# A change to a kernel

A Trainium2 kernel in raw Bass. Each change is traced through the code before it is run; then its result is given, and at the end why.

## The inputs

From the reference program:

~~~python
D_MODEL = 1024
BATCH = 1
SEQ = 512
DEPTH = 1
HEAD_DIM = 64
NA_HEADS = 8
NB_HEADS = 8
NB_KV_HEADS = 2
GRID_W = 64
NA_KH_MAX = 8
NA_KW = 16
WIN = 128
BLOCK = 128
ROPE_THETA = 10000.0
D_FF = 2816
EPS = 1e-6
WIDTH_A = NA_HEADS * HEAD_DIM
WIDTH_BQ = NB_HEADS * HEAD_DIM
WIDTH_BKV = NB_KV_HEADS * HEAD_DIM
D_IN = 3 * WIDTH_A + WIDTH_BQ + 2 * WIDTH_BKV + 2 * D_MODEL
SPLITS = (WIDTH_A, 2 * WIDTH_A, 3 * WIDTH_A,
          3 * WIDTH_A + WIDTH_BQ,
          3 * WIDTH_A + WIDTH_BQ + WIDTH_BKV,
          3 * WIDTH_A + WIDTH_BQ + 2 * WIDTH_BKV,
          3 * WIDTH_A + WIDTH_BQ + 2 * WIDTH_BKV + D_MODEL)
DEPTH_2 = 2
N_MIXERS = 2
CONV_K = 4
M_INNER = 2 * D_MODEL
M_HEADS = 4
M_DV = M_INNER // M_HEADS
M_DK = M_DV // 2
M_CHUNK = 64
R_WIDTH = 3 * D_MODEL // 2
R_BLOCKS = 8
R_BS = R_WIDTH // R_BLOCKS
LRU_C = 8.0
N_A = (DEPTH_2 + 1) // 2
N_B = DEPTH_2 // 2
_drawn_inputs = setup_inputs
def setup_inputs(seed=0):
    out = dict(first_inputs(seed))
    for name, value in second_inputs(seed + 1).items():
        if name != "x":
            out[name + "_2"] = value
    return out
def setup_inputs(seed=0):
    import zlib
    import numpy as np
    out = dict(_drawn_inputs(seed))
    spreads = {}
    factors = {'ffn1_norm': 3.975,
     'mix_norm': 8.0,
     'na_rpb': 5.038,
     'sink_logit': 8.0,
     'ffn2_norm': 4.755,
     'm_conv_b_2': 3.162,
     'm_b_i_2': 64.0,
     'm_skip_2': 3.59,
     'r_b_a_2': 55.734,
     'r_b_x_2': 29.102,
     'm_norm_w_2': 3.101}
    for name, (base, spread) in spreads.items():
        noise = np.random.default_rng([zlib.crc32(name.encode()), seed]).standard_normal(out[name].shape)
        drawn = base * np.exp(spread * noise) if base else spread * noise
        out[name] = __import__('jax').numpy.asarray(drawn.astype(out[name].dtype))
    for name, factor in factors.items():
        out[name] = (out[name] * factor).astype(out[name].dtype)
    return out
~~~

## The kernel

This version passes the check below. Parts that the changes do not touch are left out, as marked.

~~~python
import math
from contextlib import ExitStack, contextmanager
import concourse.bass as bass
from concourse import mybir
F32 = mybir.dt.float32
F32R = mybir.dt.float32r
ACT = mybir.ActivationFunctionType
ALU = mybir.AluOpType
AX_X = mybir.AxisListType.X
P = 128
T = 512
D = 1024
DC = D // P
UB = 8
# ... lines 15 to 20 left out
M_HEADS = 4
M_DV = 512
M_DK = 256
# ... lines 24 to 26 left out
F_PLAIN = 6
N_SP = 8
# ... lines 29 to 128 left out
class Lin:
# ... lines 130 to 133 left out
    def v(self, scale=1):
        return self.c * scale if self.i is None else self.i * (self.m * scale) + self.c * scale
# ... lines 136 to 141 left out
class Steps:
    def __init__(self, engine, sem):
        self.engine, self.sem, self.at = engine, sem, Lin(0)
    def __call__(self, ins):
        ins.then_inc(self.sem, 1)
        self.at = self.at + 1
    def wait(self):
        self.engine.wait_ge(self.sem, self.at.v())
    @contextmanager
    def turns(self, i, n, per):
        start = self.at.c
        self.at = Lin(start, per, i)
        yield
# ... lines 155 to 164 stand in the diff
SP_SLOT = [(j + 2) % 4 for j in range(N_PROD - 1)] + [2]
SP_SLOT_FREE = [max([i for i in range(j) if SP_SLOT[i] == SP_SLOT[j]], default=None) for j in range(N_PROD)]
SP_LAST_IN = [max(j for j in range(N_PROD) if SP_SLOT[j] == k) for k in range(2)]
DOWN1_AFTER = SP_AT[1, 5]
DOWN1_SLOT_FREE = [max(j for j in range(DOWN1_AFTER + 1) if SP_SLOT[j] == k) for k in range(2)]
SP_BANKS = ((3, 4), (5, 6), (7, 2))
H1, H2 = slice(0, T // 2), slice(T // 2, T)
def build_program(nc, x_in, w_in, mat_in, vec_in, bias_in, rope_in, maskb_in, ident_in, causal_in, out):
    ctx = ExitStack()
    with ctx:
        def sb(name, shape, dt=F32, scope=ctx):
            return scope.enter_context(nc.sbuf_tensor(name, shape, dt))
        def sem(name):
            return ctx.enter_context(nc.semaphore(name))
# ... lines 179 to 192 left out
        w_raw = sb("w_raw", [P, 2, UB * P])
        w_hi = sb("w_hi", [P, 2, UB * P], F32R)
        w_lo = sb("w_lo", [P, 2, UB * P], F32R)
        u_hi = sb("u_hi", [P, DC, T], F32R)
        u_lo = sb("u_lo", [P, DC, T], F32R)
        with ExitStack() as s:
            hid_hi = sb("hid_hi", [P, 8, T], F32R, s)
# ... lines 200 to 208 stand in the diff
            with ExitStack() as s2:
                xs = sb("xs", [P, 4, UB * P], F32, s2)
                with ExitStack() as s3:
                    w_hi2 = sb("w_hi2", [P, 2, UB * P], F32R, s3)
                    w_lo2 = sb("w_lo2", [P, 2, UB * P], F32R, s3)
                with ExitStack() as s3:
                    uf = sb("uf", [P, DC, T], F32, s3)
                    with ExitStack() as s4:
                        gate = sb("gate", [P, T], F32, s4)
                        gate_act = sb("gate_act", [P, T], F32, s4)
                        up = sb("up", [P, T], F32, s4)
                        hid = sb("hid", [P, T], F32, s4)
                        sqb = sb("sqb", [P, 2, T], F32, s4)
                        sumsqb = sb("sumsqb", [P, T], F32, s4)
                    with ExitStack() as s4:
                        acc = sb("acc", [P, 2, 2, T], F32, s4)
                        part3 = sb("part3", [P, 2, T], F32, s4)
                        ga1 = sb("ga1", [P, T], F32, s4)
        with ExitStack() as s:
# ... lines 228 to 235 left out
            with ExitStack() as s2:
                v_win = sb("v_win", [P, 4, 2, T], F32, s2)
                bias = sb("bias", [P, 2, 2, 3 * 256], F32, s2)
                qk_b = sb("qk_b", [P, 5, T], F32, s2)
                v_b = sb("v_b", [P, 4, P], F32, s2)
                mask_b = sb("mask_b", [P, 3 * P], F32, s2)
                rstd_col = sb("rstd_col", [P, 4], F32, s2)
                row = sb("row", [P, 2, 8], F32, s2)
                with ExitStack() as s3:
                    rope = sb("rope", [P, 2, T], F32, s3)
                    swapped = sb("swapped", [P, 2, T], F32, s3)
                    rot_sin = sb("rot_sin", [P, T], F32, s3)
                    v_a = sb("v_a", [P, 4, T], F32, s3)
                with ExitStack() as s3:
                    prob = sb("prob", [P, 2, 2, 385], F32, s3)
                    rope_rest = sb("rope_rest", [P, 1020], F32, s3)
                    prob_t = sb("prob_t", [P, 2, 2, 384], F32, s3)
            with ExitStack() as s2:
                merged_hi = sb("merged_hi", [P, DC, T], F32R, s2)
                merged_lo = sb("merged_lo", [P, DC, T], F32R, s2)
                branch = sb("branch", [P, 2, T], F32, s2)
                merged = sb("merged", [P, 2, T], F32, s2)
        with ExitStack() as s:
# ... lines 259 to 264 left out
            with ExitStack() as s2:
                q_hi = sb("q_hi", [P, 2, T], F32R, s2)
                q_lo = sb("q_lo", [P, 2, T], F32R, s2)
                k_hi = sb("k_hi", [P, 2, T - P], F32R, s2)
                k_lo = sb("k_lo", [P, 2, T - P], F32R, s2)
                q_end = sb("q_end", [P, 2, P], F32, s2)
                k_end = sb("k_end", [P, 2, P], F32, s2)
                z_act = sb("z_act", [P, 4, T], F32, s2)
# ... lines 273 to 283 left out
            with ExitStack() as s2:
                g_rows = [sb(f"g_row{k}", [4, T], F32, s2) for k in range(10)]
# ... lines 286 to 314 left out
        bank = [banks[:, k, :] for k in range(8)]
# ... lines 316 to 339 left out
        u_lo_ready = sem("u_lo_ready")
        x_scaled = sem("x_scaled")
        gate_acted = sem("gate_acted")
        hid_ready = sem("hid_ready")
        hid_hi_ready = sem("hid_hi_ready")
# ... lines 345 to 354 stand in the diff
        c_ready = sem("c_ready")
        m_hi = sem("m_hi")
        m_lo = sem("m_lo")
        m_used = sem("m_used")
        uf_ready = sem("uf_ready")
        xs_sum = sem("xs_sum")
# ... lines 361 to 454 left out
        tokens_squared = sem("tokens_squared")
        tokens_summed = sem("tokens_summed")
        stored = sem("stored")
        block = ctx.enter_context(nc.Block())
        def slot_of(pair, pair2, j):
# ... lines 460 to 466 stand in the diff
            return t[:, k, :].rearrange("p (k t) -> p k t", k=4)
        def hids(f, p, k):
            return PER_F * f + F_PLAIN + 2 * p + k
        def pairs_split(f, p):
            return (F_PLAIN + N_SP) * f + F_PLAIN + p + 1
        PER_F = F_PLAIN + 2 * N_SP
        QUARTERS = ((0, H1), (1, H1), (1, H2))
        T1, T2, T3, T4 = range(4)
# ... lines 475 to 518 left out
        def _(pe):
# ... lines 520 to 595 left out
            def pair_product(f, j):
                k, p = SP_SEQ[j]
                q = N_SP * f + p
                o = bank[SP_BANKS[{2: 1, 5: 2, 3: 2}.get(k, 0)][p % 2]]
                pe.wait_ge(m_lo, N_PROD * f + j + 1)
                if j == 0:
                    pe.wait_ge(combo_lo, 7 * (f + 1))
                if k == 1 and p >= 2:
                    pe.wait_ge(gate_acted, hids(f, p - 2, 2))
# ... lines 605 to 618 left out
                for c in range(2):
                    for kk in range(4):
# ... lines 621 to 623 left out
                        else:
                            t = (T4, T1, T2, T3)[k - 4]
# ... lines 626 to 632 left out
            def down_columns(f, part, u0, g0):
                last = len(DOWN_PARTS[part]) - 1
                column_at = u0 + 2 * F_PLAIN + DC * part, g0 + 2 * F_PLAIN + DC * part
                def column(m, ks):
# ... lines 637 to 640 left out
                    for k in ks:
                        if m == 0 and part == 0:
                            pe.wait_ge(hid_lo_ready, (F_PLAIN + N_SP) * f + k + 1)
# ... lines 644 to 1125 left out
        def _(act):
# ... lines 1127 to 1133 left out
            def norm_chunk(q, m, nu, gcol):
                act.wait_ge(sq_added, m.v() + 9 * q if m.i is not None else 9 * q + m.c)
                if nu is not None:
                    col = vecs[:, bass.ds(m.v() + gcol, 1)] if m.i is not None else vecs[:, gcol + m.c:gcol + m.c + 1]
                    nc.scalar.activation(at_chunk(u_hi, m), at_chunk(x, m), ACT.Copy, scale=col).then_inc(u_hi_ready, 1)
# ... lines 1139 to 1144 left out
            def norm_rms(q):
                act.wait_ge(stat_ready, q + 1)
                nc.scalar.activation(rms[:, :], stat[:, :], ACT.Sqrt, bias=eps[:, 0:1], scale=1.0 / D).then_inc(rms_ready, 1)
            def double_chunk(m):
                act.wait_ge(sq_added, 27 + m.v(2))
                nc.scalar.activation(at_chunk(u_hi, m), at_chunk(x, m), ACT.Copy, scale=gg[:, bass.ds(m.v(), 1)]).then_inc(u_hi_ready, 1)
                nc.scalar.activation(sq[:, m.slot:m.slot + 1, :], at_chunk(x, m), ACT.Square, scale=EPS ** 0.5).then_inc(sq_ready, 1)
                nc.scalar.activation(sqb[:, m.slot:m.slot + 1, :], at_chunk(x, m), ACT.Square,
                                     scale=vecs[:, bass.ds(m.v() + V_FINAL, 1)]).then_inc(sq_ready, 1)
            def ffn(f, q, q_next, nu_next, gcol, u0, g0):
                def gate_silu(i):
                    act.wait_ge(bank_read, g0 + 2 * i + 3)
                    nc.scalar.activation(gate_act[:, :], gate[:, :], ACT.Silu).then_inc(gate_acted, 1)
# ... lines 1158 to 1171 left out
                act.preload_act_table(ACT.Silu)
# ... lines 1173 to 1185 left out
                with act.Fori(3 if f == 0 else 1, F_PLAIN) as i:
# ... lines 1187 to 1189 left out
                    nc.scalar.activation(gate_act[:, :], gate[:, :], ACT.Silu).then_inc(gate_acted, 1)
# ... lines 1191 to 1200 left out
                            norm_chunk(q_next, Lin(e, 2, i), nu_next, gcol)
                        else:
                            double_chunk(Lin(e, 2, i))
            def pairs_high(f, u0):
                down = [u0 + 2 * F_PLAIN + DC * part for part in range(3)]
# ... lines 1206 to 1225 stand in the diff
                        act.wait_ge(m_used, N_PROD * f + SP_SLOT_FREE[j] + 1)
                    if j in (2, 3):
                        act.wait_ge(unit_used, down[0] + DC - 3 + j)
                    if j in (DOWN1_AFTER + 1, DOWN1_AFTER + 2):
                        act.wait_ge(unit_used, down[1] + DC - 2 + j - DOWN1_AFTER)
                    nc.scalar.activation(slot_of(w_hi, w_hi2, j), product_source(k, p), ACT.Copy).then_inc(m_hi, 1)
                def combo_high(k, order):
                    act.wait_ge(xs_sum, 4 * f + order)
                    nc.scalar.activation(xs_hi[:, k, :], xs[:, k, :], ACT.Copy).then_inc(combo_hi, 1)
# ... lines 1235 to 1239 left out
                def ran(k, p):
                    act.wait_ge(m_used, N_PROD * f + SP_AT[k, p] + 1)
                def snap_p1(p):
                    ran(1, p)
                    if p >= 2:
                        act.wait_ge(hid_lo_ready, pairs_split(f, p - 2))
                    nc.scalar.activation(acc[:, p % 2, 0, :], bank[SP_BANKS[0][p % 2]][:, :], ACT.Copy).then_inc(snapped, 1)
                def snap_p6(p):
                    ran(6, p)
                    if p >= 2:
                        act.wait_ge(hid_lo_ready, pairs_split(f, p - 2))
                    nc.scalar.activation(acc[:, p % 2, 1, :], bank[SP_BANKS[0][p % 2]][:, :], ACT.Copy).then_inc(snapped, 1)
                def snap_p7(p):
                    ran(7, p)
                    if p >= 2:
                        act.wait_ge(hid_ready, hids(f, p - 2, 2))
                    nc.scalar.activation(part3[:, p % 2, :], bank[SP_BANKS[0][p % 2]][:, :], ACT.Copy).then_inc(snapped, 1)
                def silu_first(p):
# ... lines 1258 to 1267 stand in the diff
                    nc.scalar.activation(hid_hi[:, c0:c0 + 2, :].rearrange("p c (h t) -> p h c t", h=2),
                                         acc[:, p % 2, :, :].rearrange("p h (c t) -> p h c t", c=2), ACT.Copy).then_inc(hid_hi_ready, 1)
                for m in range(DC - 2):
                    if m < 4:
                        combo_high((T1, T3, T2, T4)[m], m + 1)
# ... lines 1273 to 1275 left out
                for j in range(4):
                    mat_high(j)
                snap_p1(0)
                mat_high(4)
                mat_high(5)
# ... lines 1281 to 1328 stand in the diff
                silu_first(p)
                act.wait_ge(m_used, N_PROD * f + SP_LAST_IN[1] + 1)
                split_raw(Lin(down[2] + 1))
                pair_high(p)
            def start_high(m):
                if m < 2 or m % 2 == 0:
                    act.wait_ge(x_loaded[m if m < 2 else m // 2 + 1], 16)
                nc.scalar.activation(u_hi[:, m, :], x[:, m, :], ACT.Copy, scale=vecs[:, V_FFN1 + m:V_FFN1 + m + 1]).then_inc(u_hi_ready, 1)
# ... lines 1337 to 1358 left out
            for t in range(4):
                nc.scalar.activation(v_a[:, t, :], bank[3 + t][:, :], ACT.Copy, scale=rstd_col[:, t:t + 1]).then_inc(va_ready, 1)
# ... lines 1361 to 1370 left out
            def attended_hi(q):
                act.wait_ge(attended, 4 * q + 4)
                y = ya_hi if q < 4 else yb_hi
                if q < 4:
                    dst = y[:, q, :].rearrange("p (r j c) -> p j r c", j=4, r=8)
                    nc.scalar.activation(dst, bank[3].rearrange("p (j r c) -> p j r c", j=4, r=8), ACT.Copy).then_inc(att_hi_ready, 1)
# ... lines 1377 to 1433 left out
            def x_silu(h, c):
                act.wait_ge(conv_ready, 4 * h + c + 1)
                nc.scalar.activation(xc[:, h % 2, c, :], xc[:, h % 2, c, :], ACT.Silu).then_inc(xc_ready, 1)
                act.wait_ge(xc_ready, 4 * h + c + 1)
                nc.scalar.activation(xch[:, c, :], xc[:, h % 2, c, :], ACT.Copy).then_inc(xc_hi_ready, 1)
            def q_or_k(which, h):
                act.wait_ge(unit_used, unit_of(which, h).c + 1)
                end, dst, n, scale = (q_end, q_hi, T, M_DK ** -0.5) if which == "Q" else (k_end, k_hi, T - P, 1.0)
                for e in range(2):
                    b = bank[linear_bank(which, h, e)]
                    nc.scalar.activation(end[:, e, :], b[:, T - P:T], ACT.Copy, scale=scale)
                    nc.scalar.activation(dst[:, e, :], b[:, 0:n], ACT.Copy, scale=scale).then_inc(qk_hi_ready, 1)
# ... lines 1446 to 1461 left out
            def z_silu(h, c):
                act.wait_ge(bank_read, evicted("Z", h, c))
                nc.scalar.activation(z_act[:, c, :], z_act[:, c, :], ACT.Silu).then_inc(z_ready, 1)
            def v_copies(h):
                act.wait_ge(unit_used, unit_of("V", h, 1).c + 1)
                for t in range(4):
                    dst = v_hi[:, t, :] if t < 3 else v_m[:, :]
                    nc.scalar.activation(dst, bank[V_BANKS[t]][:, :], ACT.Copy).then_inc(v_m_ready, 1)
# ... lines 1470 to 1475 left out
            def den_square(h):
                act.wait_ge(den_ready, h + 1)
                nc.scalar.activation(den[:, :], bank[3][:, :], ACT.Square, scale=(4 * EPS) ** 0.5).then_inc(den_squared, 1)
# ... lines 1479 to 1490 left out
            def head_rms(h):
                act.wait_ge(m_stat, 2 * h + 2)
                nc.scalar.activation(den[:, :], bank[3][:, :], ACT.Sqrt, scale=1.0 / M_DV).then_inc(m_rms, 1)
            def y_hi(h, c):
                act.wait_ge(y_ready, 4 * h + c + 1)
                dst = yh if h < M_HEADS - 1 else xch
                nc.scalar.activation(dst[:, c, :], hh[:, c, :], ACT.Copy).then_inc(y_hi_ready, 1)
# ... lines 1498 to 1500 left out
            nc.scalar.activation(rms[:, :], bank[3][:, :], ACT.Sqrt, bias=eps[:, 1:2], scale=1.0 / D).then_inc(rms_ready, 1)
# ... lines 1502 to 1504 left out
            nc.scalar.activation(g_rows[3][:, :], g_rows[2][:, :], ACT.Exp, scale=-1.0).then_inc(gates_act, 1)
# ... lines 1506 to 1529 left out
            nc.scalar.activation(rms[:, :], bank[4][:, :], ACT.Sqrt, bias=eps[:, 0:1], scale=1.0 / (EPS * D)).then_inc(rms_ready, 1)
# ... lines 1531 to 1660 left out
            def g_silu(p, c):
                act.wait_ge(bank_read, G_PAIR0 + G_PAIR * p + 3 + c + 3)
                nc.scalar.activation(g_act[:, c, :], g_pre[:, c, :], ACT.Silu).then_inc(g_ready, 1)
            def decay_tanh(p, c):
                act.wait_ge(rgates, 6 * p + 3)
                nc.scalar.activation(decay[:, c, :], rgate[:, p % 2, c, :], ACT.Exp, scale=rate[:, 3, 3 * p + c:3 * p + c + 1]).then_inc(r_act, 1)
                if p > 0:
                    act.wait_ge(ry_lo_ready, 3 * (p - 1) + c + 1)
                nc.scalar.activation(tanh[:, c, :], rgate[:, p % 2, c, :], ACT.Tanh, scale=rate[:, 4, 3 * p + c:3 * p + c + 1]).then_inc(r_act, 1)
# ... lines 1670 to 1681 left out
            for p in range(4):
# ... lines 1683 to 1709 left out
                if p == 0:
                    act.wait_ge(rate_dve, 1)
                    nc.scalar.activation(rate[:, 1, :], rate[:, 0, :], ACT.Exp, scale=-1.0).then_inc(rate_act, 1)
# ... lines 1713 to 1742 left out
            for m in range(DC - 2):
# ... lines 1744 to 1746 left out
                if m in POOL_LAST:
                    act.wait_ge(sq_ready, DC * 6 + m + 1)
                    nc.scalar.activation(x[:, m, :], x[:, m, :], ACT.Copy, scale=vecs[:, V_FINAL2 + m:V_FINAL2 + m + 1])\
                      .then_inc(gain_ready, 1)
            for h in range(2):
# ... lines 1752 to 1757 left out
                nc.scalar.activation(rms_col[:, 2 * h:2 * h + 2], sums, ACT.Sqrt, bias=eps[:, 0:1], scale=1.0 / D)\
# ... lines 1759 to 1762 left out
        def _(dve):
# ... lines 1764 to 1773 left out
            def split_lo(n):
                dve.wait_ge(hi_ready, (n + 1).v())
                nc.vector.tensor_tensor(w_lo[:, n.slot, :], w_raw[:, n.slot, :], w_hi[:, n.slot, :].bitcast(F32), ALU.subtract)\
                  .then_inc(lo_ready, 1)
            def lo_part(dst, src, hi):
                return nc.vector.tensor_tensor(dst, src, hi.bitcast(F32), ALU.subtract)
            def unit_done(n):
                dve.wait_ge(unit_used, (n + 1).v())
            def scaled(dst, g, b=None):
                return nc.vector.tensor_tensor(dst, bank[g.slot if b is None else b][:, :], rstd[:, :], ALU.mult)
            def u_lo_chunk(nu, m, gcol, g=None):
# ... lines 1785 to 1787 left out
                nc.vector.scalar_tensor_tensor(at_chunk(u_lo, m), at_chunk(x, m), col, at_chunk(u_hi, m).bitcast(F32),
                                               ALU.mult, ALU.subtract).then_inc(u_lo_ready, 1)
# ... lines 1790 to 1796 left out
            def add_to_x(m, g, factor, b=None):
                nc.vector.scalar_tensor_tensor(at_chunk(x, m), bank[g.slot if b is None else b][:, :].unsqueeze(1), factor, at_chunk(x, m),
                                               ALU.mult, ALU.add).then_inc(bank_read, 1)
            def ffn(f, q, nu_next, gcol, u0, g0, g_next=None):
                def activated(i):
                    dve.wait_ge(gate_acted, f * PER_F + i + 1)
                    nc.vector.tensor_tensor(hid[:, :], gate_act[:, :], up[:, :], ALU.mult).then_inc(hid_ready, 1)
                    dve.wait_ge(hid_hi_ready, f * (F_PLAIN + N_SP) + i + 1)
                    lo_part(hid_lo[:, i:i + 1, :], hid[:, :].unsqueeze(1), hid_hi[:, i:i + 1, :]).then_inc(hid_lo_ready, 1)
                def held(i, split, gate_ahead=False):
                    unit_done(Lin(u0 + 2 * i))
                    scaled(gate[:, :], None, HELD_BANKS[2 * i]).then_inc(bank_read, 1)
                    if split is not None:
                        split_lo(Lin(u0 + split))
                    unit_done(Lin(u0 + 2 * i + 1))
                    scaled(up[:, :], None, HELD_BANKS[2 * i + 1]).then_inc(bank_read, 1)
                    if gate_ahead:
                        dve.wait_ge(gate_acted, f * PER_F + i + 1)
# ... lines 1815 to 1835 left out
                def chunk(i, n, g, between=None, last=False):
# ... lines 1837 to 1846 left out
                    split = f * (F_PLAIN + N_SP) + i + 1 if n.i is None else Lin(f * (F_PLAIN + N_SP) + 1, 1, i).v()
                    at = slice(i, i + 1) if n.i is None else bass.ds(i, 1)
                    dve.wait_ge(gate_acted, acted)
# ... lines 1850 to 1853 left out
                    dve.wait_ge(hid_hi_ready, split)
                    lo_part(hid_lo[:, at, :], hid[:, :].unsqueeze(1), hid_hi[:, at, :]).then_inc(hid_lo_ready, 1)
# ... lines 1856 to 1865 left out
                def two_sums():
                    combo_sum(T1, f)
                    combo_sum(T3, f)
# ... lines 1869 to 1877 left out
                        u_lo_chunk(nu_next, Lin(e, 2, i), gcol, g_next)
            def combo_sum(k, f):
                b11, b12, b21, b22 = [quarter(uf, kh, half) for kh in range(2) for half in (H1, H2)]
                dve.wait_ge(uf_ready, DC * (f + 1))
                if k == T2:
# ... lines 1883 to 1890 stand in the diff
                def mat_low(j):
# ... lines 1892 to 1910 stand in the diff
                def quarter_low(k):
                    kh, half = QUARTERS[k]
                    dve.wait_ge(combo_hi, 7 * f + (4, 6, 7)[k])
                    lo_part(quarter(u_lo, kh, half), quarter(uf, kh, half), quarter(u_hi, kh, half)).then_inc(combo_lo, 1)
                def ran(k, p):
                    dve.wait_ge(m_used, N_PROD * f + SP_AT[k, p] + 1)
                def up_first(p):
                    ran(2, p)
                    dve.wait_ge(snapped, 3 * (N_SP * f + p) + 1)
                    nc.vector.tensor_tensor(acc[:, p % 2, 0, :], bank[SP_BANKS[1][p % 2]][:, :], acc[:, p % 2, 0, :], ALU.add)\
                      .then_inc(c_ready, 1)
                def gate_second(p):
                    ran(5, p)
                    dve.wait_ge(snapped, 3 * (N_SP * f + p) + 3)
                    nc.vector.tensor_tensor(part3[:, p % 2, :], bank[SP_BANKS[2][p % 2]][:, :], part3[:, p % 2, :], ALU.add)\
                      .then_inc(c_ready, 1)
                def up_second(p):
                    ran(3, p)
                    dve.wait_ge(snapped, 3 * (N_SP * f + p) + 2)
                    nc.vector.tensor_tensor(acc[:, p % 2, 1, :], bank[SP_BANKS[2][p % 2]][:, :], acc[:, p % 2, 1, :], ALU.add)\
                      .then_inc(c_ready, 1)
                def hid_first(p):
                    dve.wait_ge(c_ready, 3 * (N_SP * f + p) + 1)
                    dve.wait_ge(gate_acted, hids(f, p, 2))
                    nc.vector.tensor_tensor(acc[:, p % 2, 0, :], acc[:, p % 2, 0, :], ga1[:, :], ALU.mult).then_inc(hid_ready, 1)
                def hid_second(p):
                    dve.wait_ge(c_ready, 3 * (N_SP * f + p) + 3)
                    dve.wait_ge(gate_acted, hids(f, p, 1))
                    nc.vector.tensor_tensor(acc[:, p % 2, 1, :], acc[:, p % 2, 1, :], part3[:, p % 2, :], ALU.mult).then_inc(hid_ready, 1)
                def pair_low(p):
                    c0 = 2 * (p % 4)
                    dve.wait_ge(hid_hi_ready, pairs_split(f, p))
                    lo_part(hid_lo[:, c0:c0 + 2, :].rearrange("p c (h t) -> p h c t", h=2),
                            acc[:, p % 2, :, :].rearrange("p h (c t) -> p h c t", c=2),
                            hid_hi[:, c0:c0 + 2, :].rearrange("p c (h t) -> p h c t", h=2)).then_inc(hid_lo_ready, 1)
# ... lines 1946 to 1948 left out
                for m in range(DC):
                    if m < 2:
                        combo_sum((T2, T4)[m], f)
                    if 1 <= m < 5:
                        combo_low((T1, T3, T2, T4)[m - 1], m)
                    if 3 <= m < 6:
                        quarter_low(m - 3)
                    if m < DC - 2:
                        split_lo(Lin(down[0] + 2 + m))
# ... lines 1958 to 2012 stand in the diff
                hid_second(p - 1)
                mat_low(N_PROD - 1)
                pair_low(p - 1)
                up_first(p)
                gate_second(p)
                split_lo(Lin(down[2]))
                hid_first(p)
                up_second(p)
                hid_second(p)
                split_lo(Lin(down[2] + 1))
                pair_low(p)
            def convolve(dst, src, w, b, c):
                step(nc.vector.tensor_scalar(dst, src[:, c, 0:T], w(0), b, ALU.mult, ALU.add))
                for j in range(1, 4):
                    step.wait()
                    ins = nc.vector.scalar_tensor_tensor(dst, src[:, c, j:j + T], w(j), dst, ALU.mult, ALU.add)
# ... lines 2029 to 2031 left out
            def halves_lo(n):
                for half, high, done in ((slice(0, 4 * P), first_hi, first_lo), (slice(4 * P, 8 * P), hi_ready, lo_ready)):
                    dve.wait_ge(high, n + 1)
                    nc.vector.tensor_tensor(w_lo[:, n, half], w_raw[:, n, half], w_hi[:, n, half].bitcast(F32), ALU.subtract)\
# ... lines 2036 to 2068 left out
            for k in range(5):
# ... lines 2070 to 2078 left out
                nc.vector.tensor_tensor(qk_b[:, k, :], qk_b[:, k, :], rot_sin[:, :], ALU.add).then_inc(rotated, 1)
            unit_done(Lin(U_MIX + 17))
            scaled(vb_rows, Lin(G_MIX + 13)).then_inc(bank_read, 1)
            def gate_scaled_at(u):
                unit_done(Lin(U_MERGE0 + u))
                dst = gate_a[:, u, :] if u < DC else gate_b[:, u - DC, :]
                nc.vector.tensor_tensor(dst, bank[u % 2 if u < DC else 0][:, :], rstd[:, :], ALU.mult).then_inc(bank_read, 1)
# ... lines 2086 to 2094 left out
            for t in range(N_PAIRS + 2):
# ... lines 2096 to 2109 left out
                if t < N_PAIRS:
# ... lines 2111 to 2126 left out
                    nc.vector.scalar_tensor_tensor(prob[:, t % 2, :, cols], scores_of(t), SCALE, table, ALU.mult, ALU.add)\
# ... lines 2128 to 2144 left out
            for c in range(DC):
# ... lines 2146 to 2154 left out
                nc.vector.tensor_tensor(merged[:, c % 2, :], branch[:, 0, :], branch[:, 1, :], ALU.add).then_inc(merged_ready, 1)
# ... lines 2156 to 2173 left out
            def scaled_out(dst, *name):
                unit_done(unit_of(*name))
                evict(nc.vector.tensor_tensor(dst, bank[linear_bank(*name)][:, :], rstd[:, :], ALU.mult), *name)
            def x_evict(h, c):
                at = 4 * h + c
                if at >= 2:
                    dve.wait_ge(xm_lo_ready, at - 1)
                    dve.wait_ge(conv_ready, at - 1)
# ... lines 2182 to 2203 left out
            def q_or_k_lo(which, h):
                top, dst, n, scale = (q_hi, q_lo, T, M_DK ** -0.5) if which == "Q" else (k_hi, k_lo, T - P, 1.0)
                for e in range(2):
                    dve.wait_ge(qk_hi_ready, 4 * h + 2 * "QK".index(which) + e + 1)
                    nc.vector.scalar_tensor_tensor(dst[:, e, :], bank[linear_bank(which, h, e)][:, 0:n], scale,
                                                   top[:, e, :].bitcast(F32), ALU.mult, ALU.subtract).then_inc(qk_read, 1)
# ... lines 2210 to 2251 left out
            def y_lo(h, c):
                dve.wait_ge(y_hi_ready, 4 * h + c + 1)
                dst, top = (yl, yh) if h < M_HEADS - 1 else (xcl, xch)
                lo_part(dst[:, c, :], hh[:, c, :], top[:, c, :]).then_inc(y_lo_ready, 1)
# ... lines 2256 to 2309 left out
            nc.vector.tensor_tensor(a_row[:, :], i_row[:, :], cum_f[:, :], ALU.subtract).then_inc(gates_dve, 1)
# ... lines 2311 to 2324 left out
            nc.vector.tensor_scalar(cum_f[:, :], e_row[:, :], math.log(4 * EPS), -70.0, ALU.add, ALU.max).then_inc(gates_dve, 1)
# ... lines 2326 to 2518 left out
            def b_square(p, c):
                dve.wait_ge(a_squared, 3 * p + c + 1)
                nc.vector.scalar_tensor_tensor(tanh[:, c, :], rgate[:, p % 2, c, :], 1.0, tanh[:, c, :], ALU.add, ALU.mult)\
# ... lines 2522 to 2526 left out
            def scan(p, c, with_input=True):
# ... lines 2528 to 2530 left out
                nc.vector.tensor_tensor_scan(rgate[:, p % 2, c, :], decay[:, c, :], igate[:, c, :], 0.0, ALU.mult, ALU.add)\
# ... lines 2532 to 2539 left out
            for p in range(4):
# ... lines 2541 to 2580 left out
                if p == 0:
                    dve.wait_ge(rate_act, 2)
                    step.wait()
                    step(nc.vector.tensor_tensor(rates[2], rates[3], rates[2], ALU.add))
# ... lines 2585 to 2618 left out
            for k in range(DC - 1, 2 * DC - 2):
# ... lines 2620 to 2624 left out
                if k == DC - 1:
                    for m in HALF_LAST:
                        unit_done(Lin(U_ROUT + m))
                        nc.vector.scalar_tensor_tensor(x[:, m, :], bank[ROUT_BANKS[m]][:, :], 1.0, x[:, m, :], ALU.mult, ALU.add)                          .then_inc(part_added, 1)
            def add_tokens(m, h):
                dve.wait_ge(tokens_done, 2 * h + m - HALF_LAST[0] + 1)
                nc.vector.scalar_tensor_tensor(x[:, m, TOKENS[h]], bank[TOKEN_BANKS[h][m - HALF_LAST[0]]][:, TOKENS[h]], 1.0, x[:, m, TOKENS[h]],
                                               ALU.mult, ALU.add).then_inc(tokens_added, 1)
# ... lines 2633 to 2660 left out
        def _(pool):
            step = Steps(pool, pool_step)
            def norm_sum(q, chunks=DC):
                if q > 0:
                    pool.wait_ge(stat_ready, q)
                nc.gpsimd.memset(sumsq[:, :], 0.0).then_inc(sq_added, 1)
                for m in range(chunks):
                    pool.wait_ge(sq_ready, DC * q + m + 1)
                    pool.wait_ge(sq_added, 9 * q + m + 1)
                    nc.gpsimd.tensor_tensor(sumsq[:, :], sumsq[:, :], sq[:, m % 2, :], ALU.add).then_inc(sq_added, 1)
# ... lines 2671 to 2702 stand in the diff
            norm_sum(1)
            pool.wait_ge(stat_ready, 2)
            pool.dma_start(rope[:, :, :], rope_in).then_inc(tab_loaded, 16)
            pool.dma_start(mask_b[:, :], maskb_in).then_inc(tab_loaded, 16)
            for h in range(4):
                pool.dma_start(bias[:, h // 2, h % 2, :], bias_in[h]).then_inc(bias_loaded[h // 2], 16)
# ... lines 2709 to 2724 left out
            pool.wait_ge(hid_ready, hids(1, N_SP - 1, 1))
            nc.gpsimd.memset(sumsq[:, :], 0.0).then_inc(sq_added, 1)
            nc.gpsimd.memset(sumsqb[:, :], 0.0).then_inc(sq_added, 1)
            for m in range(DC):
                for k, (total, part) in enumerate(((sumsq, sq), (sumsqb, sqb))):
                    pool.wait_ge(sq_ready, 24 + 2 * m + k + 1)
                    pool.wait_ge(sq_added, 27 + 2 + 2 * m + k)
                    nc.gpsimd.tensor_tensor(total[:, :], total[:, :], part[:, m % 2, :], ALU.add).then_inc(sq_added, 1)
# ... lines 2733 to 2738 left out
            def mask(h):
                pool.wait_ge(nm_loaded, 16 * (h + 1))
                nc.gpsimd.tensor_tensor(nmask[:, :].rearrange("p (s t) -> p s t", s=4), nm[:, h % 2, :].rearrange("p (s t) -> p s t", s=4),
                                        causal[:, :].unsqueeze(1).to_broadcast([P, 4, P]), ALU.add).then_inc(nmask_ready, 1)
# ... lines 2743 to 2752 left out
            for h in range(M_HEADS):
# ... lines 2754 to 2760 left out
                step(nc.gpsimd.tensor_tensor(hsum[:, :], hh[:, 0, :], hh[:, 1, :], ALU.add))
                pool.wait_ge(h_ready, 4 * h + 3)
                step.wait()
                step(nc.gpsimd.tensor_tensor(hsum[:, :], hsum[:, :], hh[:, 2, :], ALU.add))
                pool.wait_ge(h_ready, 4 * h + 4)
                step.wait()
                nc.gpsimd.tensor_tensor(hsum[:, :], hsum[:, :], hh[:, 3, :], ALU.add).then_inc(h_summed, 1)
# ... lines 2768 to 2774 left out
                for c in range(4):
# ... lines 2776 to 2778 left out
                    nc.gpsimd.tensor_tensor(hsum[:, :], den[:, :] if c == 0 else hsum[:, :], sq[:, c % 2, :], ALU.add)\
# ... lines 2780 to 2795 left out
            for h in range(2):
                pool.wait_ge(tokens_squared, 2 * h + 1)
                pool.wait_ge(sq_added, 9 * 6 + 1 + HALF_LAST[0])
                nc.gpsimd.tensor_tensor(sumsq[:, TOKENS[h]], sumsq[:, TOKENS[h]], sq[:, 0, TOKENS[h]], ALU.add).then_inc(tokens_summed, 1)
# ... lines 2800 to 2803 left out
def blocks(w, pairs):
    import numpy as np
    u = np.zeros((P, UB * P), np.float32)
# ... lines 2807 to 2935 left out
    return rope.astype(np.float32), mask, np.eye(P, dtype=np.float32), np.where(k >= q, 0, far).astype(np.float32)
# ... lines 2937 to 2956 left out
~~~

## The check

Each version is built for the chip and then run in the instruction-level simulator with its race detector on. The run must end, and the outputs must be finite and agree with the reference within bounds. A version can fail by a data race, a semaphore race, a deadlock, NaN or inf, wrong values, a read of memory that it has not written, or a refusal by the build. The simulator fills memory that was never written with NaN and refuses most reads of bytes that still belong to an earlier tile.

## Change 1, to the kernel above

~~~diff
--- before.py
+++ after.py
@@ -155,10 +155,11 @@
         assert self.at.c - start == per, (self.at.c - start, per)
         self.at = Lin(start + n * per)
 def sp_products():
-    seq = [(5, 0), (1, 0), (2, 0), (6, 0), (1, 1), (7, 0), (5, 1), (4, 0), (6, 1), (3, 0), (7, 1), (2, 1)]
-    for p in range(1, N_SP - 1):
-        seq += [(1, p + 1), (4, p), (5, p + 1), (6, p + 1), (3, p), (7, p + 1), (2, p + 1)]
-    return seq + [(4, N_SP - 1), (3, N_SP - 1)]
+    seq = [(5, 0), (1, 0), (2, 0), (6, 0), (1, 1), (7, 0), (5, 1), (4, 0), (3, 0), (6, 1), (2, 1), (7, 1)]
+    for p in range(1, N_SP - 2):
+        seq += [(1, p + 1), (5, p + 1), (4, p), (3, p), (6, p + 1), (2, p + 1), (7, p + 1)]
+    p = N_SP - 1
+    return seq + [(1, p), (5, p), (4, p - 1), (6, p), (3, p - 1), (7, p), (2, p), (4, p), (3, p)]
 SP_SEQ = sp_products()
 N_PROD = len(SP_SEQ)
 SP_AT = {kp: j for j, kp in enumerate(SP_SEQ)}
@@ -200,9 +201,8 @@
             hid_lo = sb("hid_lo", [P, 8, T], F32R, s)
             m1 = sb("m1", [P, 2, UB * P], F32, s)
             m2 = sb("m2", [P, UB * P], F32, s)
-            m3 = sb("m3", [P, UB * P], F32, s)
             m4 = sb("m4", [P, UB * P], F32, s)
-            mx = sb("mx", [P, UB * P], F32, s)
+            mx = sb("mx", [P, 2, UB * P], F32, s)
             xs_hi = sb("xs_hi", [P, 4, UB * P], F32R, s)
             with ExitStack() as s2:
                 xs_lo = sb("xs_lo", [P, 4, UB * P], F32R, s2)
@@ -345,10 +345,8 @@
         hid_lo_ready = sem("hid_lo_ready")
         m1_loaded = [sem("m1_loaded0"), sem("m1_loaded1")]
         m2_loaded = sem("m2_loaded")
-        m3_loaded = sem("m3_loaded")
         m4_loaded = sem("m4_loaded")
-        mx_ready = sem("mx_ready")
-        m_summed = sem("m_summed")
+        mx_loaded = [sem("mx_loaded0"), sem("mx_loaded1")]
         combo_hi = sem("combo_hi")
         combo_lo = sem("combo_lo")
         snapped = sem("snapped")
@@ -460,7 +458,9 @@
             k = SP_SLOT[j]
             return pair[:, k, :] if k < 2 else pair2[:, k - 2, :]
         def product_source(k, p):
-            return (None, m1[:, p % 2, :], m2[:, :], m2[:, :], m4[:, :], mx[:, :], m1[:, p % 2, :], m3[:, :])[k]
+            if k in (1, 7):
+                return m1[:, p % 2, :]
+            return m2[:, :] if k == 2 else m4[:, :] if k == 4 else mx[:, p % 2, :]
         def quarter(t, kh, half):
             return t[:, 4 * kh:4 * kh + 4, half]
         def combo(t, k):
@@ -1206,20 +1206,14 @@
                 def mat_high(j):
                     k, p = SP_SEQ[j]
                     q = N_SP * f + p
-                    if k == 1:
-                        act.wait_ge(m1_loaded[p % 2], 16 * (q // 2 + 1))
+                    if k in (1, 7):
+                        act.wait_ge(m1_loaded[p % 2], 32 * (q // 2) + (16 if k == 1 else 32))
                     if k == 2:
                         act.wait_ge(m2_loaded, 16 * (q + 1))
-                    if k == 3:
-                        act.wait_ge(m_summed, 3 * q + 3)
                     if k == 4:
                         act.wait_ge(m4_loaded, 16 * (q + 1))
-                    if k == 5:
-                        act.wait_ge(mx_ready, 32 * (q + 1))
-                    if k == 6:
-                        act.wait_ge(m_summed, 3 * q + 2)
-                    if k == 7:
-                        act.wait_ge(m_summed, 3 * q + 1)
+                    if k in (5, 6, 3):
+                        act.wait_ge(mx_loaded[p % 2], 64 * (q // 2) + {5: 32, 6: 48, 3: 64}[k])
                     if j == 0:
                         act.wait_ge(combo_lo, 7 * (f + 1))
                     if SP_SLOT_FREE[j] is not None:
@@ -1258,10 +1252,10 @@
                     ran(4, p)
                     if p >= 1:
                         act.wait_ge(hid_ready, hids(f, p - 1, 1))
-                    nc.scalar.activation(ga1[:, :], bank[SP_BANKS[0][p % 2]][:, :], ACT.Silu).then_inc(gate_acted, 1)
+                    nc.scalar.activation(ga1[:, :], bank[SP_BANKS[0][p % 2]][:, :], ACT.Silu, scale=-1.0).then_inc(gate_acted, 1)
                 def silu_second(p):
                     act.wait_ge(c_ready, 3 * (N_SP * f + p) + 2)
-                    nc.scalar.activation(part3[:, p % 2, :], part3[:, p % 2, :], ACT.Silu).then_inc(gate_acted, 1)
+                    nc.scalar.activation(part3[:, p % 2, :], part3[:, p % 2, :], ACT.Silu, scale=-1.0).then_inc(gate_acted, 1)
                 def pair_high(p):
                     c0 = 2 * (p % 4)
                     act.wait_ge(hid_ready, hids(f, p, 2))
@@ -1281,48 +1275,50 @@
                 snap_p6(0)
                 mat_high(6)
                 mat_high(7)
+                snap_p1(1)
+                mat_high(8)
                 snap_p7(0)
-                mat_high(8)
-                snap_p1(1)
                 mat_high(9)
                 silu_second(0)
                 mat_high(10)
+                mat_high(11)
                 silu_first(0)
-                mat_high(11)
                 for p in range(1, N_SP - 1):
                     at = SP_AT[1, p + 1]
-                    snap_p6(p)
                     mat_high(at)
                     if at == DOWN1_AFTER:
                         act.wait_ge(m_used, N_PROD * f + DOWN1_SLOT_FREE[0] + 1)
                         split_raw(Lin(down[1]))
-                        snap_p7(p)
                         pair_high(p - 1)
+                        snap_p6(p)
                         act.wait_ge(m_used, N_PROD * f + DOWN1_SLOT_FREE[1] + 1)
                         split_raw(Lin(down[1] + 1))
+                        snap_p7(p)
+                        silu_second(p)
                         snap_p1(p + 1)
-                        silu_second(p)
                         for m in range(DC - 2):
                             split_raw(Lin(down[1] + 2 + m))
-                    mat_high(at + 1)
-                    if at != DOWN1_AFTER:
+                        for e in range(1, 5):
+                            mat_high(at + e)
+                    else:
+                        pair_high(p - 1)
+                        snap_p6(p)
+                        mat_high(at + 1)
+                        mat_high(at + 2)
                         snap_p7(p)
-                        pair_high(p - 1)
-                    mat_high(at + 2)
-                    mat_high(at + 3)
-                    if at != DOWN1_AFTER:
+                        mat_high(at + 3)
+                        silu_second(p)
                         snap_p1(p + 1)
-                        silu_second(p)
-                    mat_high(at + 4)
+                        mat_high(at + 4)
+                    mat_high(at + 5)
                     silu_first(p)
-                    mat_high(at + 5)
                     mat_high(at + 6)
                 p = N_SP - 1
                 snap_p6(p)
                 mat_high(N_PROD - 2)
+                pair_high(p - 1)
                 snap_p7(p)
                 mat_high(N_PROD - 1)
-                pair_high(p - 1)
                 silu_second(p)
                 act.wait_ge(m_used, N_PROD * f + SP_LAST_IN[0] + 1)
                 split_raw(Lin(down[2]))
@@ -1883,8 +1879,12 @@
                     dve.wait_ge(xs_sum, 4 * f + 1)
                 if k == T4:
                     dve.wait_ge(xs_sum, 4 * f + 3)
-                left, right = {T1: (b12, b11), T3: (b22, b12), T2: (b22, combo(xs, T1)), T4: (b21, combo(xs, T2))}[k]
-                nc.vector.tensor_tensor(combo(xs, k), left, right, ALU.subtract).then_inc(xs_sum, 1)
+                if k in (T1, T3):
+                    left, right = {T1: (b11, b12), T3: (b22, b12)}[k]
+                    nc.vector.tensor_tensor(combo(xs, k), left, right, ALU.subtract).then_inc(xs_sum, 1)
+                else:
+                    left, right = {T2: (combo(xs, T1), b22), T4: (combo(xs, T2), b21)}[k]
+                    nc.vector.scalar_tensor_tensor(combo(xs, k), left, -1.0, right, ALU.mult, ALU.subtract).then_inc(xs_sum, 1)
             def pairs_low(f, u0, g0):
                 down = [u0 + 2 * F_PLAIN + DC * part for part in range(3)]
                 g_down = [g0 + 2 * F_PLAIN + DC * part for part in range(3)]
@@ -1892,19 +1892,6 @@
                     k, p = SP_SEQ[j]
                     dve.wait_ge(m_hi, N_PROD * f + j + 1)
                     lo_part(slot_of(w_lo, w_lo2, j), product_source(k, p), slot_of(w_hi, w_hi2, j)).then_inc(m_lo, 1)
-                def first_sums(p):
-                    q = N_SP * f + p
-                    dve.wait_ge(m1_loaded[p % 2], 16 * (q // 2 + 1))
-                    dve.wait_ge(m3_loaded, 16 * (q + 1))
-                    nc.vector.tensor_tensor(m3[:, :], m1[:, p % 2, :], m3[:, :], ALU.subtract).then_inc(m_summed, 1)
-                    dve.wait_ge(mx_ready, 32 * (q + 1))
-                    dve.wait_ge(m_lo, N_PROD * f + SP_AT[1, p] + 1)
-                    nc.vector.tensor_tensor(m1[:, p % 2, :], mx[:, :], m1[:, p % 2, :], ALU.subtract).then_inc(m_summed, 1)
-                def last_sum(p):
-                    q = N_SP * f + p
-                    dve.wait_ge(m_summed, 3 * q + 2)
-                    dve.wait_ge(m_lo, N_PROD * f + SP_AT[2, p] + 1)
-                    nc.vector.tensor_tensor(m2[:, :], m2[:, :], m1[:, p % 2, :], ALU.subtract).then_inc(m_summed, 1)
                 def combo_low(k, order):
                     dve.wait_ge(combo_hi, 7 * f + (1, 2, 3, 5)[order - 1])
                     lo_part(xs_lo[:, k, :], xs[:, k, :], xs_hi[:, k, :]).then_inc(combo_lo, 1)
@@ -1958,55 +1945,48 @@
                     else:
                         mat_low(m - DC + 2)
                     down_add(0, m)
-                first_sums(0)
-                mat_low(2)
-                mat_low(3)
-                last_sum(0)
-                mat_low(4)
-                mat_low(5)
+                for j in range(2, 6):
+                    mat_low(j)
                 up_first(0)
-                mat_low(6)
-                mat_low(7)
-                first_sums(1)
+                for j in range(6, 9):
+                    mat_low(j)
                 gate_second(0)
-                mat_low(8)
-                mat_low(9)
+                for j in range(9, 12):
+                    mat_low(j)
                 hid_first(0)
-                mat_low(10)
-                mat_low(11)
-                last_sum(1)
+                up_second(0)
+                hid_second(0)
                 for p in range(1, N_SP - 1):
                     at = SP_AT[1, p + 1]
                     mat_low(at)
-                    up_second(p - 1)
-                    hid_second(p - 1)
                     if at == DOWN1_AFTER:
                         split_lo(Lin(down[1]))
                         pair_low(p - 1)
+                        up_first(p)
                         split_lo(Lin(down[1] + 1))
-                        up_first(p)
                         gate_second(p)
-                        first_sums(p + 1)
                         for m in range(DC):
                             if m < DC - 2:
                                 split_lo(Lin(down[1] + 2 + m))
                             if m == DC - 1:
                                 mat_low(at + 1)
                             down_add(1, m)
+                        mat_low(at + 2)
+                        mat_low(at + 3)
                     else:
+                        pair_low(p - 1)
                         mat_low(at + 1)
-                        pair_low(p - 1)
-                        first_sums(p + 1)
-                    mat_low(at + 2)
-                    if at != DOWN1_AFTER:
                         up_first(p)
+                        mat_low(at + 2)
                         gate_second(p)
-                    mat_low(at + 3)
+                        mat_low(at + 3)
                     mat_low(at + 4)
                     mat_low(at + 5)
                     hid_first(p)
                     mat_low(at + 6)
-                    last_sum(p + 1)
+                    if p < N_SP - 2:
+                        up_second(p)
+                        hid_second(p)
                 p = N_SP - 1
                 mat_low(N_PROD - 2)
                 up_second(p - 1)
@@ -2671,32 +2651,71 @@
             def load_matrices(f):
                 def load(dst, p, k, sem):
                     pool.dma_start(dst, mat_in[4 * (N_SP * f + p) + k]).then_inc(sem, 16)
+                def add(dst, p, k, sem):
+                    pool.dma_start(dst, mat_in[4 * (N_SP * f + p) + k], accum_op=ALU.add).then_inc(sem, 16)
+                def split(k, p):
+                    pool.wait_ge(m_lo, N_PROD * f + SP_AT[k, p] + 1)
                 def a11(p):
                     if p >= 2:
-                        pool.wait_ge(m_summed, 3 * (N_SP * f + p - 2) + 3)
+                        split(7, p - 2)
                     load(m1[:, p % 2, :], p, 0, m1_loaded[p % 2])
-                def split(k, p):
-                    pool.wait_ge(m_lo, N_PROD * f + SP_AT[k, p] + 1)
-                a11(0)
-                for p in range(N_SP):
-                    q = N_SP * f + p
+                def a21(p):
+                    if p >= 2:
+                        split(3, p - 2)
+                    load(mx[:, p % 2, :], p, 2, mx_loaded[p % 2])
+                def s1(p):
+                    pool.wait_ge(mx_loaded[p % 2], 64 * ((N_SP * f + p) // 2) + 16)
+                    add(mx[:, p % 2, :], p, 3, mx_loaded[p % 2])
+                def s2(p):
+                    split(5, p)
+                    add(mx[:, p % 2, :], p, 0, mx_loaded[p % 2])
+                def s3(p):
+                    split(1, p)
+                    add(m1[:, p % 2, :], p, 2, m1_loaded[p % 2])
+                def s4(p):
+                    split(6, p)
+                    add(mx[:, p % 2, :], p, 1, mx_loaded[p % 2])
+                def a12(p):
                     if p >= 1:
-                        pool.wait_ge(m_summed, 3 * (q - 1) + 2)
-                        split(5, p - 1)
-                    load(mx[:, :], p, 2, mx_ready)
-                    pool.wait_ge(mx_ready, 32 * q + 16)
-                    pool.dma_start(mx[:, :], mat_in[4 * q + 3], accum_op=ALU.add).then_inc(mx_ready, 16)
-                    if p >= 1:
-                        split(7, p - 1)
-                    load(m3[:, :], p, 2, m3_loaded)
+                        split(2, p - 1)
+                    load(m2[:, :], p, 1, m2_loaded)
+                def a22(p):
                     if p >= 1:
                         split(4, p - 1)
                     load(m4[:, :], p, 3, m4_loaded)
-                    if p < N_SP - 1:
-                        a11(p + 1)
-                    if p >= 1:
-                        split(3, p - 1)
-                    load(m2[:, :], p, 1, m2_loaded)
+                a21(0)
+                a11(0)
+                a12(0)
+                s1(0)
+                a21(1)
+                a11(1)
+                a22(0)
+                s1(1)
+                s2(0)
+                s3(0)
+                a12(1)
+                s4(0)
+                s3(1)
+                a11(2)
+                s2(1)
+                a22(1)
+                a21(2)
+                s4(1)
+                s1(2)
+                a12(2)
+                a11(3)
+                for p in range(1, N_SP - 1):
+                    s3(p + 1)
+                    s2(p + 1)
+                    a22(p + 1)
+                    if p + 2 < N_SP:
+                        a21(p + 2)
+                    s4(p + 1)
+                    if p + 2 < N_SP:
+                        s1(p + 2)
+                        a12(p + 2)
+                    if p + 3 < N_SP:
+                        a11(p + 3)
             pool.dma_start(ident[:, :], ident_in).then_inc(ident_loaded, 16)
             norm_sum(0)
             load_matrices(0)
~~~

### Trace

1. The hunks in order.
 - `sp_products`: reorders SP_SEQ, and with it SP_AT.
 - Buffers: `m3` (4096 B) goes and `mx` gains a second plane (4096 B), so the total does not move.
 - Semaphores: `m3_loaded`, `mx_ready` and `m_summed` go; `mx_loaded[0..1]` arrives.
 - `product_source`: k=7 reads `m1`, and k=5,6,3 read `mx[p%2]`.
 - `mat_high`: new load counts.
 - Silu: both activations get `scale=-1.0`.
 - ACT schedule: moves the `snap_*`, `silu_*` and `pair_high` calls.
 - `combo_sum`: signs of T1, T2 and T4.
 - DVE: `first_sums` and `last_sum` go, and the schedule is reordered.
 - Pool: the sums become accumulating DMAs.

2. Sequence length and indices. The prologue has 12 entries, p=1..5 add 35, and the tail adds 9: N_PROD = 56, as before (12 + 42 + 2). `SP_AT[1,p+1]` is 12, 19, 26, 33, 40, and 47 for p=6. The ACT loop at p=6 covers 47..53, and then N_PROD-2=54 and 55 follow. DOWN1_AFTER = SP_AT[1,5] = 33, so p=4 takes the special branch. Every j is issued once on ACT (0..11, then 12..53, 54, 55) and once on DVE (in the p=4 branch 33, 34, 35, 36, then 37, 38, 39). The counts agree.

3. Pool loads and `mx_loaded`. For p=0 the increments are a21 to 16, s1 to 32, s2 to 48 and s4 to 64. `mat_high` waits for {5: 32, 6: 48, 3: 64}. s1 waits for 16 before accumulating, which meets the Trainium skill's DMA warning that an accumulate needs the earlier DMA's semaphore. s2 waits `split(5,0)`, m_lo >= 1, which follows mat_high(0) and hence 32. s4 waits `split(6,0)`, m_lo >= 4, after 48. For p=2, q//2=1 gives 96, 112 and 128, and a21(2) waits `split(3,0)`, m_lo >= 9, after 64. The counts hold, and the waits name the last reader (the DVE low split, itself after ACT's high copy).

4. `m1_loaded`: a11 gives 16 and s3 gives 32. k=1 waits 32*(q//2)+16 and k=7 waits +32. s3(0) waits m_lo >= 2, which is (1,0) at j=1. a11(2) waits `split(7,0)`, m_lo >= 6. `m2` is reloaded by a12 after `split(2,p-1)`, and `m4` after `split(4,p-1)`. The removed `m_summed` waits guarded in-place sums that no longer exist. Accumulating from the Pool queue is the SWDGE form, which is the legal one.

5. Can Pool block a product that it waits on? Its waits in the prologue run m_lo >= 1, 2, 3, 4, 5, 6, 7, 8, 9, 10, 11, 12 in order. Each needs only loads issued earlier: s2(0) precedes (6,0) at j=3, s3(0) precedes (7,0) at j=5, and s4(0) after m_lo 4 precedes (3,0) at j=8. For trip p=1: s3(2) needs j=12, s2(2) j=13, a22(2) j=14, a21(3) j=15, s4(2) j=16, a12(3) j=17, a11(4) j=18. This is the sequence order again. At the end (p=6), s3(7) needs j=47, s2(7) j=48, a22(7) j=49 and s4(7) j=50. No cycle appears.

6. Does the ACT reorder keep the meaning of `snapped` counts? ACT now issues, from the context and the added lines: `snap_p1(0)`, ..., `snap_p6(0)`, `mat_high(6)`, `mat_high(7)`, `snap_p1(1)`, `mat_high(8)`, `snap_p7(0)`, `mat_high(9)`. Each snap increments `snapped` by 1. The values are therefore p1(0)=1, p6(0)=2, p1(1)=3, p7(0)=4. Before the change p7(0) was 3 and p1(1) was 4.

7. Consumers. `up_first(p)` waits 3p+1: for p=0 that is 1, correct, and for p=1 it is 4, at which p1(1) is already in. `up_second(0)` waits 2, correct. `gate_second(p)` waits `3 * (N_SP * f + p) + 3`: for p=0, f=0 that is 3, now reached by `snap_p1(1)`, before `snap_p7(0)`.
 `gate_second(0)` then reads and writes `part3[:, 0, :]`, and `snap_p7(0)` writes that same `part3[:, 0, :]`.

8. Is the pair ordered some other way? The other wait in `gate_second(0)` is `ran(5, 0)`, m_used >= 1. Before it DVE runs mat_low(6..8), and mat_low(8) waits m_hi >= 9, given by mat_high(8). ACT issues mat_high(8) before `snap_p7(0)`, so that does not cover it. mat_low(9), which would need mat_high(9) behind the snap, comes after `gate_second(0)`. `up_first(0)` waits only `ran(2, 0)` and snapped 1. No printed line orders ACT's write before DVE's access.
 Neither does anything hold ACT's write until DVE is finished. If DVE goes first, it reads `part3` unfilled. For f=1 the count is 24+3=27 against p7(0)=28, so the same hole returns.

9. Later trips. In p=1 ACT issues p6(1)=5, p7(1)=6 and `snap_p1(2)`=7. The p=1 waits are 4, 5 and 6, so the counts are back in step. In the p=4 branch the order is p6, p7, silu_second, p1(5), also in step. At the tail, p6(7) and p7(7) come last. Only the prologue is out of step.

10. PE side. Lines 605 to 618 may carry further `snapped` waits for banks 3 and 4; they are left out, so no finding rests on them. (4,0) and `snap_p7(0)` share bank 3, and that closure is unseen.

11. `c_ready` order: up_first(0)=1, gate_second(0)=2, up_second(0)=3, up_first(1)=4. The waits are 3p+1, 3p+2 and 3p+3, which agree. `hid_ready` keeps hid_first(0), hid_second(0), hid_first(1), as `hids` expects.

12. Signs. S2 becomes S1+A11 and S3 becomes A11+A21, which needs some blocks stored negated by the host. The packing lines are left out and no hunk touches them, so a wrong-value suspicion stays open. It would show only at the final comparison.

13. Weighing. The `part3` overlap is unordered on every schedule, since the count 3 always belongs to `snap_p1(1)`. It is met early in f=0, ahead of any output comparison. An unfilled read depends on timing, and wrong values depend on unseen lines. The forecast is a data race between ACT's `snap_p7(0)` and DVE's `gate_second(0)`.

Verdict before the run: it fails with a data race (chance of passing: 4 in 100).

### Result

The version failed with a data race.

~~~text
RaceCondition: Single-core race (core 0)
WRITE(part3) without proper synchronization with prior op WRITE(part3) which is DVE instruction #101, but this WRITE is only synchronized with DVE instructions through #96.
Prior Instruction I-12917 : DVE TensorTensor wait:S[snapped]>=3 out=[dt.float32@part3_set:[[1024, 128], [1, 512]]] in=[dt.float32@banks_set+3584:[[4096, 128], [1, 512]], dt.float32@part3_set:[[1024, 128], [1, 512]]] op=AluOpType.add  update:S[c_ready]++1
Current Instruction I-10331 : ACT Activation wait:S[m_used]>=6 out=[dt.float32@part3_set:[[1024, 128], [1, 512]]] in=[dt.float32@banks_set+1536:[[4096, 128], [1, 512]], 0, 1, 0] func=ActivationFunctionType.Copy  update:S[snapped]++1
~~~

## Trying a fix

Steps 6 to 8 found this: I-12917 is `gate_second(0)`, passing `snapped` >= 3 on `snap_p1(1)`; I-10331, with `m_used` >= 6, is `snap_p7(0)`. The repair must make `snap_p7(0)` the third increment, so only those two calls' order is restored.

~~~diff
--- before.py
+++ after.py
@@ -1276,7 +1276,7 @@
                 mat_high(6)
                 mat_high(7)
-                snap_p1(1)
                 mat_high(8)
                 snap_p7(0)
+                snap_p1(1)
                 mat_high(9)
                 silu_second(0)
~~~

The prologue counts become p1(0)=1, p6(0)=2, p7(0)=3, p1(1)=4, matching `gate_second(0)` and `up_first(1)` for both f. `mat_high(8)` needs only `m_used` >= 5, so it does not need `snap_p1(1)`, and no wait cycle appears. The reversed signs of T1, T2 and T4 fit the sums and `scale=-1.0` without any repacking, which eases step 12's doubt. The left-out waits of the PE remain the chief risk; space is unchanged. Chance of passing: 87 in 100.

The patched version passed the check.

The run confirms that the restored order of the snaps cures the fault; the patched version was not run on a chip. Only the earlier place of `snap_p1(1)`, ahead of `mat_high(8)` and `snap_p7(0)`, is given up. "must make" is too strong for `part3` alone: there `gate_second(0)` could instead wait for one count more. "`mat_high(8)` needs only `m_used` >= 5" is false: (3, 0) has k=3, so it also waits for `mx_loaded[0]` >= 64.

## Why change 1 failed

The rule comes from the code: a counting wait proves a write only if the increments that it must have counted include that write's own or one ordered after the write. Before the change `snap_p7(0)` stood ahead of `snap_p1(1)`, and that order protected `part3`.

A chip could be harmed too (not run): the Trainium skill's overview says engines synchronize only through semaphores. DVE may add to an unfilled `part3`, or ACT may overwrite the sum.

The trace in hindsight. The forecast of the trace was right, and steps 6 to 8 decided it. Step 12 was false in one point: the new sums need no blocks stored negated by the host. With the blocks as before, they are the old scheme with A21 and A22 negated. The sign changes of T1, T2 and T4 in `combo_sum` carry that, and `scale=-1.0` in both Silu activations undoes the negated gate. No hunk touches the packing. Step 10 left a doubt on left-out lines: the waits guarding bank 3. The patched version differs from the failing one only in the place of `snap_p1(1)`, so its pass settles the signs within the check's bounds. For bank 3 it settles only the repaired order. It proves nothing about a chip.

To carry over. When a change reorders instructions that share one counting semaphore, number the increments again from the start and check that each consumer's constant is reached only after the write it needs, or that another wait orders the two, in the prologue as well as in the steady loop.
